# Start phase: a third modulation chunk loaded up front, with new ring arithmetic for the modulation pieces, and the position-bias row copy split by layer

A Trainium2 kernel in raw Bass, reviewed for correctness before it was run.

## The reference

~~~python
import jax, jax.numpy as jnp
from jax import lax
import numpy as np
D_MODEL = 2048
BATCH = 1
SEQ = 128
DEPTH = 2
DEC_BATCH = 1
DEC_SEQ = 128
PAST_LEN = 128
GRID_W = 64
HEAD_DIM = 128
H_A = 6
H_B = 6
KV_B = 2
REP_B = H_B // KV_B
G_C = 4
C_GROUP = 128
W_A = H_A * HEAD_DIM
W_B = H_B * HEAD_DIM
W_C = G_C * C_GROUP
MIX_WIDTH = W_A + W_B + W_C
NA_ROWS = 8
NA_COLS = 16
WIN = 128
BLK = 128
CHUNK = 128
D_FF = -(-8 * D_MODEL // (3 * 256)) * 256
N_MOD = 6
ROPE_BASE = 10000.0
NORM_EPS = 1e-6
ATTN_SCALE = HEAD_DIM ** -0.5
Q_A = 0
K_A = Q_A + W_A
V_A = K_A + W_A
Q_B = V_A + W_A
K_B = Q_B + W_B
V_B = K_B + KV_B * HEAD_DIM
U_C = V_B + KV_B * HEAD_DIM
V_C = U_C + W_C
IN_WIDTH = V_C + W_C
kernel_name = 'hybrid_prefix_diffusion_step'
def rms_norm(x, g):
    x32 = x.astype(jnp.float32)
    y = x32 * lax.rsqrt(jnp.mean(x32 * x32, axis=-1, keepdims=True) + NORM_EPS)
    return (y * g.astype(jnp.float32)).astype(x.dtype)
def layer_norm(x, g, b):
    x32 = x.astype(jnp.float32)
    mu = jnp.mean(x32, axis=-1, keepdims=True)
    xc = x32 - mu
    y = xc * lax.rsqrt(jnp.mean(xc * xc, axis=-1, keepdims=True) + NORM_EPS)
    return (y * g.astype(jnp.float32) + b.astype(jnp.float32)).astype(x.dtype)
def rope_1d(x, pos):
    half = x.shape[-1] // 2
    freqs = ROPE_BASE ** (-jnp.arange(half, dtype=jnp.float32) / half)
    ang = pos.astype(jnp.float32)[:, None] * freqs[None, :]
    cos, sin = jnp.cos(ang), jnp.sin(ang)
    x32 = x.astype(jnp.float32)
    x1, x2 = x32[..., :half], x32[..., half:]
    return jnp.concatenate([x1 * cos - x2 * sin, x1 * sin + x2 * cos], axis=-1).astype(x.dtype)
def axial_rope(x):
    n = x.shape[-2]
    t = jnp.arange(n)
    half = x.shape[-1] // 2
    return jnp.concatenate([rope_1d(x[..., :half], t // GRID_W),
                            rope_1d(x[..., half:], t % GRID_W)], axis=-1)
def modulation(cond, w_mod, b_mod):
    m = jax.nn.silu(cond) @ w_mod + b_mod
    return jnp.split(m[..., None, :], N_MOD, axis=-1)
def split_projection(h, w_in):
    z = h @ w_in
    b, L, _ = z.shape
    def heads(a, nh):
        return a.reshape(b, L, nh, HEAD_DIM).transpose(0, 2, 1, 3)
    q_a = heads(z[..., Q_A:K_A], H_A)
    k_a = heads(z[..., K_A:V_A], H_A)
    v_a = heads(z[..., V_A:Q_B], H_A)
    q_b = z[..., Q_B:K_B].reshape(b, L, KV_B, REP_B, HEAD_DIM).transpose(0, 2, 3, 1, 4)
    k_b = heads(z[..., K_B:V_B], KV_B)
    v_b = heads(z[..., V_B:U_C], KV_B)
    u_c = jax.nn.gelu(z[..., U_C:V_C])
    v_c = jax.nn.gelu(z[..., V_C:IN_WIDTH])
    return q_a, k_a, v_a, q_b, k_b, v_b, u_c, v_c
def merge_heads(o_a, o_b, o_c, w_out):
    b, _, L, _ = o_a.shape
    o_a = o_a.transpose(0, 2, 1, 3).reshape(b, L, W_A)
    o_b = o_b.transpose(0, 3, 1, 2, 4).reshape(b, L, W_B)
    return jnp.concatenate([o_a, o_b, o_c], axis=-1) @ w_out
def context_attention(q, k, v, sink):
    b, g, r, s, d = q.shape
    nq = s // BLK
    qb = jnp.moveaxis(q.reshape(b, g, r, nq, BLK, d), 3, 0)
    def block(qi):
        sc = jnp.einsum('bgrqd,bgkd->bgrqk', qi, k).astype(jnp.float32) * ATTN_SCALE
        if sink is not None:
            sk = jnp.broadcast_to(sink.astype(jnp.float32)[None, :, :, None, None], (b, g, r, BLK, 1))
            sc = jnp.concatenate([sc, sk], axis=-1)
        p = jax.nn.softmax(sc, axis=-1)[..., :s].astype(v.dtype)
        return jnp.einsum('bgrqk,bgkd->bgrqd', p, v)
    out = lax.map(block, qb)
    return jnp.moveaxis(out, 0, 3).reshape(b, g, r, s, d)
def neighbourhood_attention(q, k, v, ck, cv, rpb):
    b, h, n, d = q.shape
    rows = n // GRID_W
    kr = min(NA_ROWS, rows)
    r = jnp.arange(rows)
    row_idx = jnp.clip(r - kr // 2, 0, rows - kr)[:, None] + jnp.arange(kr)[None, :]
    col = jnp.arange(GRID_W)
    c0 = jnp.clip(col - NA_COLS // 2, 0, GRID_W - NA_COLS)
    col_ok = (col[None, :] >= c0[:, None]) & (col[None, :] < c0[:, None] + NA_COLS)
    idx_r = row_idx - r[:, None] + NA_ROWS - 1
    idx_c = jnp.clip(col[None, :] - col[:, None] + NA_COLS - 1, 0, 2 * NA_COLS - 2)
    bias = rpb[:, idx_r[:, None, :, None], idx_c[None, :, None, :]].astype(jnp.float32)
    q5 = q.reshape(b, h, rows, GRID_W, d)
    k_band = k.reshape(b, h, rows, GRID_W, d)[:, :, row_idx]
    v_band = v.reshape(b, h, rows, GRID_W, d)[:, :, row_idx]
    s_loc = jnp.einsum('bhrqd,bhrjkd->bhrqjk', q5, k_band).astype(jnp.float32) * ATTN_SCALE + bias[None]
    s_loc = jnp.where(col_ok[:, None, :], s_loc, -jnp.inf).reshape(b, h, rows, GRID_W, kr * GRID_W)
    s_ctx = jnp.einsum('bhrqd,bhsd->bhrqs', q5, ck).astype(jnp.float32) * ATTN_SCALE
    p = jax.nn.softmax(jnp.concatenate([s_loc, s_ctx], axis=-1), axis=-1).astype(v.dtype)
    p_loc = p[..., :kr * GRID_W].reshape(b, h, rows, GRID_W, kr, GRID_W)
    p_ctx = p[..., kr * GRID_W:]
    out = (jnp.einsum('bhrqjk,bhrjkd->bhrqd', p_loc, v_band)
           + jnp.einsum('bhrqs,bhsd->bhrqd', p_ctx, cv))
    return out.reshape(b, h, n, d)
def window_attention(q, k, v, ck, cv, sink):
    b, g, r, n, d = q.shape
    nb = n // BLK
    span = BLK + 2 * WIN
    pad = ((0, 0), (0, 0), (WIN, WIN), (0, 0))
    kp, vp = jnp.pad(k, pad), jnp.pad(v, pad)
    idx = (jnp.arange(nb) * BLK)[:, None] + jnp.arange(span)[None, :]
    kb, vb = kp[:, :, idx], vp[:, :, idx]
    qb = q.reshape(b, g, r, nb, BLK, d)
    qpos = jnp.arange(n).reshape(nb, BLK)
    kpos = idx - WIN
    ok = ((jnp.abs(qpos[:, :, None] - kpos[:, None, :]) <= WIN)
          & (kpos[:, None, :] >= 0) & (kpos[:, None, :] < n))
    s_loc = jnp.einsum('bgrnqd,bgnkd->bgrnqk', qb, kb).astype(jnp.float32) * ATTN_SCALE
    s_loc = jnp.where(ok, s_loc, -jnp.inf)
    s_ctx = jnp.einsum('bgrnqd,bgsd->bgrnqs', qb, ck).astype(jnp.float32) * ATTN_SCALE
    sk = jnp.broadcast_to(sink.astype(jnp.float32)[None, :, :, None, None, None], (b, g, r, nb, BLK, 1))
    p = jax.nn.softmax(jnp.concatenate([s_loc, s_ctx, sk], axis=-1), axis=-1).astype(v.dtype)
    sc = ck.shape[2]
    out = (jnp.einsum('bgrnqk,bgnkd->bgrnqd', p[..., :span], vb)
           + jnp.einsum('bgrnqs,bgsd->bgrnqd', p[..., span:span + sc], cv))
    return out.reshape(b, g, r, n, d)
def chunk_gmlp(u, v, w_s, b_s, ln_g, ln_b):
    b, L, _ = v.shape
    vn = layer_norm(v, ln_g, ln_b).reshape(b, L // CHUNK, CHUNK, G_C, C_GROUP)
    s = jnp.einsum('gpq,bnqgc->bnpgc', w_s, vn) + b_s.T[None, None, :, :, None]
    return u * s.reshape(b, L, W_C)
def ffn_sublayer(x, shift, scale, gate, g_pre, g_post, w_gate, w_up, w_down):
    h = rms_norm(x, g_pre) * (1 + scale) + shift
    f = (jax.nn.silu(h @ w_gate) * (h @ w_up)) @ w_down
    return x + gate * rms_norm(f, g_post)
def setup_inputs(seed: int = 0) -> dict:
    key = jax.random.key(seed)
    ks = jax.random.split(key, 26)
    def nrm(k, shape, s):
        return jax.random.normal(k, shape, jnp.float32) * s
    D = D_MODEL
    return {
        'x_prompt': nrm(ks[0], (BATCH, SEQ, D), 1.0),
        'x_sample': nrm(ks[1], (DEC_BATCH, DEC_SEQ, D), 1.0),
        'cache_a_k': nrm(ks[2], (DEC_BATCH, DEPTH, H_A, PAST_LEN, HEAD_DIM), 1.0),
        'cache_a_v': nrm(ks[3], (DEC_BATCH, DEPTH, H_A, PAST_LEN, HEAD_DIM), 1.0),
        'cache_b_k': nrm(ks[4], (DEC_BATCH, DEPTH, KV_B, PAST_LEN, HEAD_DIM), 1.0),
        'cache_b_v': nrm(ks[5], (DEC_BATCH, DEPTH, KV_B, PAST_LEN, HEAD_DIM), 1.0),
        'c': nrm(ks[6], (DEC_BATCH, D), 1.0),
        'c_ctx': nrm(ks[7], (D,), 1.0),
        'mod_w': nrm(ks[8], (DEPTH, D, N_MOD * D), 0.5 * D ** -0.5),
        'mod_b': nrm(ks[9], (DEPTH, N_MOD * D), 0.02),
        'norm_mix_pre': 1.0 + nrm(ks[10], (DEPTH, D), 0.05),
        'norm_mix_post': 1.0 + nrm(ks[11], (DEPTH, D), 0.05),
        'norm_ffn_pre': 1.0 + nrm(ks[12], (DEPTH, D), 0.05),
        'norm_ffn_post': 1.0 + nrm(ks[13], (DEPTH, D), 0.05),
        'w_in': nrm(ks[14], (DEPTH, D, IN_WIDTH), D ** -0.5),
        'w_out': nrm(ks[15], (DEPTH, MIX_WIDTH, D), MIX_WIDTH ** -0.5),
        'rpb_a': nrm(ks[16], (DEPTH, H_A, 2 * NA_ROWS - 1, 2 * NA_COLS - 1), 0.3),
        'sink_b': nrm(ks[17], (DEPTH, KV_B, REP_B), 1.0),
        'gmlp_ln_g': 1.0 + nrm(ks[18], (DEPTH, W_C), 0.05),
        'gmlp_ln_b': nrm(ks[19], (DEPTH, W_C), 0.02),
        'gmlp_w': nrm(ks[20], (DEPTH, G_C, CHUNK, CHUNK), CHUNK ** -0.5),
        'gmlp_b': 1.0 + nrm(ks[21], (DEPTH, G_C, CHUNK), 0.1),
        'w_gate': nrm(ks[22], (DEPTH, D, D_FF), D ** -0.5),
        'w_up': nrm(ks[23], (DEPTH, D, D_FF), D ** -0.5),
        'w_down': nrm(ks[24], (DEPTH, D_FF, D), D_FF ** -0.5),
    }
def reference(x_prompt, x_sample, cache_a_k, cache_a_v, cache_b_k, cache_b_v, c, c_ctx,
              mod_w, mod_b, norm_mix_pre, norm_mix_post, norm_ffn_pre, norm_ffn_post,
              w_in, w_out, rpb_a, sink_b, gmlp_ln_g, gmlp_ln_b, gmlp_w, gmlp_b,
              w_gate, w_up, w_down):
    xp = x_prompt
    ka_list, va_list, kb_list, vb_list = [], [], [], []
    for l in range(DEPTH):
        sm, cm, gm, sf, cf, gf = modulation(c_ctx, mod_w[l], mod_b[l])
        h = rms_norm(xp, norm_mix_pre[l]) * (1 + cm) + sm
        q_a, k_a, v_a, q_b, k_b, v_b, u_c, v_c = split_projection(h, w_in[l])
        o_a = context_attention(q_a[:, :, None], k_a, v_a, None)[:, :, 0]
        o_b = context_attention(q_b, k_b, v_b, sink_b[l])
        o_c = chunk_gmlp(u_c, v_c, gmlp_w[l], gmlp_b[l], gmlp_ln_g[l], gmlp_ln_b[l])
        xp = xp + gm * rms_norm(merge_heads(o_a, o_b, o_c, w_out[l]), norm_mix_post[l])
        xp = ffn_sublayer(xp, sf, cf, gf, norm_ffn_pre[l], norm_ffn_post[l], w_gate[l], w_up[l], w_down[l])
        ka_list.append(k_a)
        va_list.append(v_a)
        kb_list.append(k_b)
        vb_list.append(v_b)
    xs = x_sample
    for l in range(DEPTH):
        sm, cm, gm, sf, cf, gf = modulation(c, mod_w[l], mod_b[l])
        h = rms_norm(xs, norm_mix_pre[l]) * (1 + cm) + sm
        q_a, k_a, v_a, q_b, k_b, v_b, u_c, v_c = split_projection(h, w_in[l])
        o_a = neighbourhood_attention(q_a, k_a, v_a, cache_a_k[:, l], cache_a_v[:, l], rpb_a[l])
        o_b = window_attention(axial_rope(q_b), axial_rope(k_b), v_b,
                               cache_b_k[:, l], cache_b_v[:, l], sink_b[l])
        o_c = chunk_gmlp(u_c, v_c, gmlp_w[l], gmlp_b[l], gmlp_ln_g[l], gmlp_ln_b[l])
        xs = xs + gm * rms_norm(merge_heads(o_a, o_b, o_c, w_out[l]), norm_mix_post[l])
        xs = ffn_sublayer(xs, sf, cf, gf, norm_ffn_pre[l], norm_ffn_post[l], w_gate[l], w_up[l], w_down[l])
    new_a_k = jnp.stack(ka_list, axis=1)
    new_a_v = jnp.stack(va_list, axis=1)
    new_b_k = jnp.stack(kb_list, axis=1)
    new_b_v = jnp.stack(vb_list, axis=1)
    return (xp, xs, new_a_k, new_a_v, new_b_k, new_b_v)
_drawn_inputs = setup_inputs
def setup_inputs(seed=0):
    import zlib
    import numpy as np
    out = dict(_drawn_inputs(seed))
    spreads = {}
    factors = {'norm_mix_post': 2.707,
     'norm_ffn_post': 2.92,
     'rpb_a': 5.05,
     'sink_b': 8.0,
     'gmlp_ln_g': 4.256,
     'gmlp_ln_b': 8.0,
     'cache_b_k': 2.89}
    for name, (base, spread) in spreads.items():
        noise = np.random.default_rng([zlib.crc32(name.encode()), seed]).standard_normal(out[name].shape)
        drawn = base * np.exp(spread * noise) if base else spread * noise
        out[name] = __import__('jax').numpy.asarray(drawn.astype(out[name].dtype))
    for name, factor in factors.items():
        out[name] = (out[name] * factor).astype(out[name].dtype)
    return out
~~~

## The kernel before

This version passed the check below.

Parts that the change does not touch are left out, as marked.

~~~python
from contextlib import ExitStack
import numpy as np
import concourse.bass as bass
from concourse import mybir
F32 = mybir.dt.float32
F32R = mybir.dt.float32r
ALU = mybir.AluOpType
ACT = mybir.ActivationFunctionType
AX_X = mybir.AxisListType.X
P = 128
D = 2048
KD = D // P
DEPTH = 2
CH = 512
ND = D // CH
NH = 6
KVB = 2
GC = 4
W_IN = 4608
W_INC = W_IN // CH
Q_A, K_A, V_A, Q_B, K_B, V_B, U_C, V_C = 0, 768, 1536, 2304, 3072, 3328, 3584, 4096
FF = 5632
FFC = FF // CH
GROUPS = [(0, 4), (4, 4), (8, 3)]
NMODC = 6 * D // CH
SCALE = float(P) ** -0.5
EPS = 1e-6
NEG = -1e30
GRID = 64
KB = 2
UNIT = KD // KB
RING = 4
LEAD = 4
IN_ONE = {1: range(0, 4), 5: range(4, 8)}
IN_FIRST, IN_SECOND = {3: range(0, 4)}, {3: range(4, 8)}
LOAD_ONE = {0: [0], 1: [1], 2: [2], 3: [3], 4: [4], 5: [5], 6: [6], 7: [7]}
LOAD_FIRST, LOAD_SECOND = ({0: [j], 2: [j + 1], 4: [j + 2], 6: [j + 3]} for j in (0, 4))
MOD_INIT = 2 * ND
MOD_WIN = W_INC // 2
MOD_OUT = [ND, 0]
APART = 4
LAST_TURN, GATE_TURN = 2, 4
# ... lines 43 to 46 left out
TURN_AT = {((0,), 2): (2,), ((0,), 6): (3,), ((0,), 12): (4,), ((0,), 14): (5,), ((1,), 2): (6,), ((1,), 6): (7,)}
# ... lines 48 to 51 left out
OUT_MODS = [{q: (h // 2, range(4 * (h % 2), 4 * (h % 2) + 4)) for h, q in enumerate((3, 6, 9, 12, 16, 18, 21, 24))},
            {2: (-1, range(4, 8))}]
OUT_FETCH = [{q + 3 + h: (mi, js[2 * h:2 * h + 2]) for q, (mi, js) in mods.items() if q > 3 for h in range(2)}
             for mods in OUT_MODS]
OUT_ENDS = [{0: -1, 24: ND - 1}, {2: -1}]
EDGE_PIECE = [104, 368, 472]
EXTRA = {g + e: (edge, e) for edge, g in enumerate(EDGE_PIECE) for e in range(RING)}
def last_use(g):
    return g - RING if g - RING not in EXTRA else g - 2 * RING
MOD_PE = [2, 3, 4, 10]
MOD_DVE = [5, 6, 7, 8, 9, 11]
MPIECES = 2 * KD
FFN_PIECE = [104, 472]
DVE_SPAN = 252
# ... lines 66 to 73 left out
DVE_PIECES = {dve_piece_at(v, i): (v, i) for v in MOD_DVE for i in range(MPIECES)}
MOD_FETCH = {g - 3: e for g, e in DVE_PIECES.items()}
MOD_REDUCE = {dve_reduce_at(v): v for v in MOD_DVE}
MOD_TAIL = {dve_reduce_at(v) + 2: v for v in MOD_DVE}
MOD_ROW = {dve_reduce_at(v) + 3: v for v in MOD_DVE}
MOD_COLS = {dve_reduce_at(v) + (7 if v == 9 else 9): v for v in MOD_DVE}
def dve_op(v, i, s=0):
    return (MOD_DVE.index(v) * MPIECES + i) * 2 + s
APART_BURSTS = (2, 4)
ATT_BURST = [1, 0]
# ... lines 84 to 93 left out
    return MOD_INIT + ND * MOD_PE.index(v)
def ring_piece(m=None, j=0, v=None, i=0):
    if v is None:
        h = 2 * m + j // 4
        return (m * UNIT + j + MPIECES * sum(d < vector_of(m) for d in MOD_DVE)
                - 4 * sum(a < h for w in MOD_PE for a in apart_halves(w)))
    return MOD_INIT * UNIT + MPIECES * (v - 2) + i - 4 * sum(len(apart_halves(w)) for w in MOD_PE if w < v)
def pe_pieces():
    return [(m, j) for m in range(MOD_INIT + ND * len(MOD_PE)) for j in range(UNIT) if not apart(m, j)]
def vector_of(m):
    return 0 if m < MOD_INIT else MOD_PE[(m - MOD_INIT) // ND]
PE_AT = {ring_piece(m, j): m * UNIT + j for m, j in pe_pieces()}
BANKS = ["A0", "A1", "B0", "B1", "M", "X0", "X1", "T"]
def attention_steps():
    s = [("burst", 0), ("z",), ("gelu", 0), ("turn", 0, 1), ("turn", 0, 3), ("turn", 0, 0), ("turn", 0, 2), ("turn", 0, 4), ("gelu", 1)]
    s += [("turn_ck", 0), ("turn_ck", 1), ("score", 0), ("burst", 1), ("top", 0), ("exp", 0), ("bias",), ("sinks",), ("turn", 1, 2)]
    s += [("turn_ws",), ("score", 1), ("top", 1), ("turn", 1, 4), ("turn", 1, 1), ("turn", 1, 3), ("exp", 1), ("soft", 0)]
    s += [("turn", 1, 0), ("turn_p", 0), ("burst", 2), ("soft", 1), ("mix", 0), ("norm_v", 0), ("keep", 0), ("turn_p", 1)]
    s += [("score", 2), ("top", 2), ("burst", 3), ("mix", 1), ("keep", 1), ("exp", 2), ("score", 3), ("top", 3), ("soft", 2)]
    s += [("gate_c", 0), ("exp", 3), ("gate",), ("burst", 4), ("lift", 0), ("turn_p", 2), ("mix", 2), ("norm_v", 1), ("soft", 3)]
    s += [("burst", 5), ("turn_p", 3), ("turn_c", 0), ("keep", 2), ("keep_c", 0), ("gate_c", 1), ("mix", 3), ("lift", 1)]
    s += [("turn_c", 1), ("burst", 6), ("keep", 3), ("keep_c", 1)]
    return s
def att_burst(l, i):
    m, h = divmod(ATT_BURST[l] + i, 2)
    return m, range(4 * h, 4 * h + 4)
BANKS_OF = {"top": "score", "exp": "score", "keep": "mix", "lift": "gate_c", "keep_c": "turn_c"}
def mod_ends(m):
    return m < MOD_INIT or m % ND == ND - 1
def mod_tail_of(m):
    return m if m < MOD_INIT else vector_tail(vector_of(m))
def vector_tail(v):
    return MOD_INIT + v - 2
QUARTER = 2 * W_INC
def start_piece(q):
    n, r = divmod(q, QUARTER)
    return n, r // 2, 2 * n + r % 2
START_BURSTS = [QUARTER * n + r for n, rs in enumerate(((1, 4, 7, 10, 14), (1, 4, 7, 10, 13, 16), (1, 4, 7, 10, 13, 16), (1, 4, 7, 13)))
                for r in rs]
START_MOD = {g: (2 + i // 2, range(4 * (i % 2), 4 * (i % 2) + 4)) for i, g in enumerate(START_BURSTS)}
START_ENDS = {g: m for g, (m, js) in START_MOD.items() if js[0] and (m < MOD_INIT or m == MOD_INIT + ND - 1)}
ATT_PIECE = QUARTER * 3 + 8
START_FETCH = {g + 3 + h: (m, js[2 * h:2 * h + 2]) for g, (m, js) in START_MOD.items() for h in range(2)}
def start_chunk(m):
    return (m % 2) * ND + m // 2
def score_banks(n):
    return [range(0, 4), range(4, 6)] if n < 2 else [range(0, 2), range(2, 4), range(4, 6)]
class Plan:
    def __init__(self):
        self.unit, self.mod, self.use = 0, 0, dict.fromkeys(BANKS, 0)
        self.fills, self.fill = dict.fromkeys(BANKS, 0), {}
        self.at = {}
        self.turn_bank = 0
        self.acc_bank = 0
        self.mark(("init",))
        self.take("X0")
        self.mods(MOD_INIT)
        for l in range(DEPTH):
            self.pre(l, 0)
            self.mark((l, "win"))
# ... lines 154 to 222 left out
def build_program(nc, a):
    plan = Plan()
    TOTAL = plan.unit * UNIT
# ... lines 226 to 229 left out
    with ExitStack() as ctx:
        def sem(name):
            return ctx.enter_context(nc.semaphore(name))
        def sb(name, shape, dt=F32, at=ctx):
            return at.enter_context(nc.sbuf_tensor(name, shape, dt))
        bank = {b: ctx.enter_context(nc.psum_tensor(f"bank_{b}", [P, CH], F32)) for b in BANKS}
        sb("to_1024", [P, 224])
        raw = sb("raw", [P, RING, KB, CH])
        mraw = sb("mraw", [P, RING, KB, CH])
        whi = sb("whi", [P, RING, KB, CH], F32R)
        wlo = sb("wlo", [P, RING, KB, CH], F32R)
        x = sb("x", [P, 2, D])
        with ExitStack() as until_keep:
            spare = sb("spare", [P, KD, 2 * P], F32, until_keep)
        xt_hi = sb("xt_hi", [P, KD, 2 * P], F32R)
        with ExitStack() as until_mix:
            gate_ffn = sb("gate_ffn", [P, 2, D], F32, until_mix)
        xt_lo = sb("xt_lo", [P, KD, 2 * P], F32R)
        ffn = ExitStack()
# ... lines 249 to 261 left out
        ffn.close()
        gate_at = [gate_mix, gate_ffn]
        z = sb("z", [P, 2, W_IN])
        qkt = sb("qkt", [P, 20, P])
# ... lines 266 to 279 left out
        mrow = sb("mrow", [P, CH])
        modt = sb("modt", [P, DEPTH * NMODC * 8])
        shift = sb("shift", [P, KD, 2])
        scal = sb("scal", [P, KD, 2])
# ... lines 284 to 303 left out
        esink = sb("esink", [P, 4, NH])
        vstat = sb("vstat", [P, 2, 6])
        vmv = sb("vmv", [P, 2, 2])
        vrstd = sb("vrstd", [P, 2])
        PADW = 2 * GRID - 1
        rpb_pad = nc.dram_tensor("rpb_pad", [DEPTH * NH * 3, PADW], F32, kind="Internal").ap()
        rpb_rows = nc.dram_tensor("rpb_rows", [GRID, DEPTH * NH * 3, PADW], F32, kind="Internal").ap()
        gate_rows = nc.dram_tensor("gate_rows", [DEPTH * 2, 2 * KD, P], F32, kind="Internal").ap()
        filled = {b: sem(f"filled_{b}") for b in BANKS}
        freed = {b: sem(f"freed_{b}") for b in BANKS}
        raw_landed = [sem(f"raw_landed_{i}") for i in range(RING)]
        mraw_landed = [sem(f"mraw_landed_{i}") for i in range(RING)]
        first_landed = [sem(f"first_landed_{i}") for i in range(2 * UNIT - RING)]
        apart_landed = [sem(f"apart_landed_{i}") for i in range(4)]
        mod_used = sem("mod_used")
        acc_step = sem("acc_step")
        acc_read = sem("acc_read")
        ones_ready = sem("ones_ready")
        hi_ready = sem("hi_ready")
        lo_ready = sem("lo_ready")
        w_used = sem("w_used")
        half_done = sem("half_done")
        const_loaded = sem("const_loaded")
        x_loaded = sem("x_loaded")
        pad_cleared = sem("pad_cleared")
        pad_filled = sem("pad_filled")
        pad_copied = sem("pad_copied")
        att_loaded = sem("att_loaded")
        vrows_clear = sem("vrows_clear")
# ... lines 333 to 337 left out
        mrow_ready = sem("mrow_ready")
        xt_ready = sem("xt_ready")
        vec_ready = sem("vec_ready")
        sq_ready = sem("sq_ready")
# ... lines 342 to 362 left out
        def weights(g):
            if g not in EXTRA:
                return whi[:, g % RING], wlo[:, g % RING]
            edge, e = EXTRA[g]
            if edge % 2:
# ... lines 368 to 372 left out
            return places[e]
        def place_free(engine, g):
            if g in EXTRA:
                if EXTRA[g] in ((1, 2), (1, 3)):
                    engine.wait_ge(acc_read, MOD_DVE.index(8) + 1)
            elif g >= RING:
                engine.wait_ge(w_used, last_use(g) + 1)
        def vec(v, l):
            c = (v * DEPTH + l) * KD
            return vcols[:, c:c + KD].unsqueeze(2).broadcast_to([P, KD, 2])
        def mod_b(l, v):
            c = P * (1 + l) + v * KD
            return vcols[:, c:c + KD].unsqueeze(2).broadcast_to([P, KD, 2])
        def mod_t(l, v):
            c = (l * 6 + v) * KD * 2
            return modt[:, c:c + KD * 2].rearrange("p (t c) -> p t c", c=2)
        def mod_done(l, v):
            gv = l * 6 + v
            return (gv + 1) * ND if gv < 2 else vector_tail(gv) + 1
        def acc_of(v, h, s):
            if v == 9:
                t = (qkt[:, 0:8, :], qkt[:, 8:16, :], ckt[:], turned_b[:])[2 * h + s]
                return t.rearrange("p h c -> p (h c)")
            return acc[:, h, s, :]
        def mod_place(q):
            if not RING <= q < 2 * UNIT:
                return mraw[:, q % RING]
            i = q - RING
            if i >= 10:
                return (hid, sil)[i - 10][:]
            t = z[:, i // 4, i % 4 * KB * CH + 4 * P:][:, 0:KB * CH] if i < 8 else qkt[:, 8 * (i - 8):8 * (i - 7), :].rearrange(
                "p h c -> p (h c)")
            return t.rearrange("p (t n) -> p t n", t=KB)
        def apart_place(n, j):
            hi = spare[:].rearrange("p k t -> p (k t)")
            lo = gate_ffn[:].rearrange("p s d -> p (s d)")
            early = (hi, 6 * 2 * P), (lo, 6 * 2 * P)
            late = (z[:, 1, :], Q_A), (z[:, 1, :], Q_B)
            t, c = (((hi, 12 * 2 * P), (lo, 12 * 2 * P)) + (late if n else early))[j % 4]
            return t[:, c:c + KB * CH].rearrange("p (t n) -> p t n", t=KB)
        def mraw_ready(engine, q):
            if RING <= q < 2 * UNIT:
                engine.wait_ge(first_landed[q - RING], 16)
            else:
                engine.wait_ge(mraw_landed[q % RING], 16 * ((q - 2 * UNIT) // RING + 2 if q >= RING else 1))
        def xt_count(l, which):
            return 8 + 9 * (2 * l + which)
        def z_complete(engine, l):
            for b in ("A0", "A1", "B0", "B1"):
                engine.wait_ge(freed[b], plan.at[(l, "att")][2][b] + 1)
        def sq_count(l, which):
            return 8 + 16 * edge_of(l, which)
        def last_edge(l, which):
            return edge_of(l, which) == 2 * DEPTH - 1
        def vec_count(l, which):
            return 2 * l + which + ND
        N_CONST = 12
        N_ATT = 12
        block = ctx.enter_context(nc.Block())
        @block.sync
        def _(sp):
            def mod_room(q):
                q -= RING
                if q < 0:
                    return
                for v in MOD_DVE:
                    i = q - ring_piece(v=v)
                    if 0 <= i < MPIECES:
                        return sp.wait_ge(acc_step, dve_op(v, i, 1) + 1)
                sp.wait_ge(mod_used, PE_AT[q] + 1)
            def mod_piece(q, lv, k, n):
                src = a["mod_w"][lv, k * P:(k + 1) * P, n:n + KB * CH].rearrange("p (t n) -> p t n", n=CH)
                mod_room(q)
                sp.dma_start(mraw[:, q % RING], src).then_inc(mraw_landed[q % RING], 16)
            def apart_piece(m, j, k, col):
                l, n = apart(m, j)
                if n == 0:
                    sp.wait_ge(w_used, (plan.at[(l, "win")][0] + W_INC) * UNIT if l else QUARTER * ND)
# ... lines 451 to 457 left out
            def piece(u, ph, src):
                if not (isinstance(u, int) and u * UNIT + ph < RING):
                    sp.wait_ge(lo_ready, u * UNIT + (ph - RING + 1))
                sp.dma_start(raw[:, ph % RING], src.rearrange("(t p) n -> p t n", p=P)).then_inc(
                    raw_landed[ph % RING], 16)
                if u * UNIT + ph in MOD_FETCH:
                    v, i = MOD_FETCH[u * UNIT + ph]
                    mod_piece(ring_piece(v=v, i=i), v // 6, i % KD, v % 6 * D + i // KD * KB * CH)
            def chunk(u, w, row0, col, pieces=UNIT, ph=0):
                for j in range(pieces):
                    piece(u, ph + j, w[row0 + j * KB * P:row0 + (j + 1) * KB * P, bass.ds(col, CH)])
            def mod_chunk(m, l, js=range(UNIT), col=None):
                for j in js:
                    q = ring_piece(m, j)
                    if m < MOD_INIT:
                        src = a["mod_w"][l, j * KB * P:(j + 1) * KB * P, col * CH:(col + 1) * CH]
                        if q >= 2 * UNIT:
                            mod_room(q)
                        sp.dma_start(mod_place(q), src.rearrange("(t p) n -> p t n", p=P)).then_inc(
                            first_landed[q - RING] if RING <= q < 2 * UNIT else mraw_landed[q % RING], 16)
                    else:
                        lv, v = divmod(vector_of(m), 6)
                        if apart(m, j):
                            apart_piece(m, j, ND * (m % ND) + j // 2, v * D + j % 2 * KB * CH)
                            continue
                        mod_piece(q, lv, ND * (m % ND) + j // 2, v * D + j % 2 * KB * CH)
            def both(u, w, col, m=0, l=0, behind={}, js=range(UNIT)):
                for j in js:
                    piece(u, j, w[j * KB * P:(j + 1) * KB * P, bass.ds(col, CH)])
                    if j in behind:
                        mod_chunk(m, l, behind[j])
            def first_unit(u, w, col):
                both(u, w, col, js=range(LEAD))
            def both_rest(u, w, col, m, l):
                for j in range(LEAD):
                    mod_chunk(m, l, LOAD_FIRST.get(j, []))
                both(u, w, col, m, l, LOAD_FIRST, range(LEAD, UNIT))
            def start_load(q):
                _, c, j = start_piece(q)
                piece(0, q, a["w_in"][0, j * KB * P:(j + 1) * KB * P, c * CH:(c + 1) * CH])
            for m in range(2):
                mod_chunk(m, 0, range(UNIT), start_chunk(m))
                for q in range(1, LEAD) if m else range(1):
                    start_load(q)
            for q in range(LEAD, ND * QUARTER):
                start_load(q)
                if q in START_FETCH:
                    m, js = START_FETCH[q]
                    mod_chunk(m, 0, js, start_chunk(m))
            for q in range(ND * QUARTER, ND * QUARTER + LEAD + 1):
                if q in START_FETCH:
                    m, js = START_FETCH[q]
                    mod_chunk(m, 0, js)
            for l in range(DEPTH):
                if l:
                    u, _, _ = plan.at[(l, "win")]
                    w = a["w_in"][l]
# ... lines 515 to 519 left out
                for i in range(7):
                    if i == 1 - l:
                        first_unit(u, w, 0)
                    mi, js = att_burst(l, i)
                    mod_chunk(m - ND + mi, l, js)
                    if i == 3:
                        both(u, w, 0, js=range(LEAD, UNIT))
                mi, js = OUT_MODS[l][min(OUT_MODS[l])]
                mod_chunk(m + mi, l, js)
                for q in range(UNIT, ND * UNIT):
                    i, j = divmod(q, UNIT)
                    both(u + i, w, i * CH, js=[j])
                    if q in OUT_FETCH[l]:
                        mi, js = OUT_FETCH[l][q]
                        mod_chunk(m + mi, l, js)
                first_unit(plan.at[(l, "up", 0)][0], a["w_gate"][l], 0)
                for g, (c0, n) in enumerate(GROUPS):
# ... lines 537 to 546 left out
                    else:
                        for i in range(ND):
                            chunk(u, a["w_down"][l], c0 * CH, i * CH, 2 * n, 2 * n * i)
                if l + 1 < DEPTH:
                    first_unit(plan.at[(l + 1, "win")][0], a["w_in"][l + 1], 0)
            sp.wait_ge(kv_stored, 16 * 4 * DEPTH)
            for s in range(2):
                for n in range(ND):
                    c = slice(n * CH, (n + 1) * CH)
                    sp.wait_ge(x_new, 16 * DEPTH - 8 + ND * s + n + 1)
                    sp.dma_start(xout[s][:, c], x[:, s, c]).then_inc(x_stored, 16)
            sp.wait_ge(x_stored, 16 * 2 * ND)
        @block.gpsimd
        def _(pool):
            own = [0]
            def link(ins):
                own[0] += 1
                ins.then_inc(pool_own, 1)
                pool.wait_ge(pool_own, own[0])
            def load(dst, src, s):
                pool.dma_start(dst, src).then_inc(s, 16)
            pool.wait_ge(vrows_clear, 1)
            for v, name in enumerate(["norm_mix_pre", "norm_mix_post", "norm_ffn_pre", "norm_ffn_post"]):
                load(vrows[v * 32:v * 32 + 32, 0, :], a[name].rearrange("l (t p) -> (l t) p", p=P), const_loaded)
            for l in range(DEPTH):
                load(vrows[0:96, 1 + l, :], a["mod_b"][l].rearrange("(t p) -> t p", p=P), const_loaded)
            load(vrows[0:16, 3, :], a["c_ctx"].rearrange("(t p) -> t p", p=P), const_loaded)
            load(vrows[16:32, 3, :], a["c"][0].rearrange("(t p) -> t p", p=P), const_loaded)
            load(vrows[32:40, 3, :], a["gmlp_b"].rearrange("l g p -> (l g) p"), const_loaded)
            load(ident[:], a["c_ident"], const_loaded)
            load(rope[:], a["c_rope"].rearrange("p (a b) -> p a b", a=2), const_loaded)
            load(edge[:], a["c_edge"], const_loaded)
            for s in range(2):
                load(x[:, s, :], xin[s], x_loaded)
            def power(src, dst, s_in, n_in, s_out):
                pool.wait_ge(s_in, n_in)
                pool.tensor_tensor(dst, src, minus_half[:, 0:dst.shape[-1]], ALU.pow).then_inc(s_out, 1)
            def gate_store(l, which):
                i = 2 * l + which
                bk, n = plan.at[(l, "gate_use", which)]
                pool.wait_ge(freed[bk], n + 2)
                pool.dma_start(gate_rows[i], gate_t[:]).then_inc(gate_stored, 16)
                pool.wait_ge(gate_stored, 16 * (i + 1))
            def gate_load(l, which):
                rows = gate_rows[2 * l + which].rearrange("(s k) c -> s (k c)", s=2)
                for s in range(2):
                    load(gate_at[which][:, s, :], rows[s:s + 1, :].broadcast_to([P, D]), gate_loaded)
            def edge_powers(l, which):
                k = 1 + 4 * edge_of(l, which)
                if last_edge(l, which):
                    for s in range(2):
                        power(ms[:, s:s + 1], rstd[:, s:s + 1], ms_ready, k + s + 1, rstd_ready)
                    return
                for s in (0, 0, 1, 1):
                    k += 1
                    power(ms[:, s:s + 1], rstd[:, s:s + 1], ms_ready, k, rstd_ready)
            power(ms[:], rstd[:], ms_ready, 1, rstd_ready)
            pool.wait_ge(xt_ready, 2)
            load(rpb_pad, a["c_zero"], pad_cleared)
            pool.wait_ge(pad_cleared, 16)
            load(rpb_pad[:, GRID - 16:GRID + 15].rearrange("(g r) c -> g r c", r=3),
                 a["rpb_a"].rearrange("l h r c -> (l h) r c")[:, 6:9, :], pad_filled)
            pool.wait_ge(pad_filled, 16)
            load(rpb_rows, rpb_pad.unsqueeze(0).broadcast_to([GRID, DEPTH * NH * 3, PADW]), pad_copied)
            pool.wait_ge(pad_copied, 16)
            for l in range(DEPTH):
                pool.wait_ge(xt_ready, xt_count(l, 0))
                pool.wait_ge(w_used, (plan.at[(l, "win")][0] + 4) * UNIT if l else ATT_PIECE)
                load(ck[:, 0:NH, :], a["cache_a_k"][0, l].rearrange("h k d -> k h d"), att_loaded)
                load(ck[:, NH:, :], a["cache_b_k"][0, l].rearrange("h k d -> k h d"), att_loaded)
                load(cv[:, 0:NH, :], a["cache_a_v"][0, l].rearrange("h k d -> k h d"), att_loaded)
                load(cv[:, NH:, :], a["cache_b_v"][0, l].rearrange("h k d -> k h d"), att_loaded)
                load(ln_g[:], a["gmlp_ln_g"][l:l + 1, :].broadcast_to([P, CH]), att_loaded)
                load(ln_b, a["gmlp_ln_b"][l:l + 1, :].broadcast_to([P, CH]), att_loaded)
                load(ws, a["gmlp_w"][l].rearrange("g p q -> p g q"), att_loaded)
                load(sink[:], a["sink_b"][l:l + 1].rearrange("l g r -> l (g r)").broadcast_to([P, NH]), att_loaded)
                for qr in range(2):
                    for kr in range(2):
                        first = (l * NH * 3 + kr - qr + 1) * PADW + GRID - 1
                        src = bass.AP(rpb_rows.tensor, first,
                                      [[DEPTH * NH * 3 * PADW - 1, GRID], [3 * PADW, NH], [1, GRID]])
                        load(bias[qr * GRID:(qr + 1) * GRID, :, kr * GRID:(kr + 1) * GRID], src, att_loaded)
                z_complete(pool, l)
                zb = z[:, 1, Q_B:V_B].rearrange("p (h c) -> p h c", c=P)
                z5 = z[:, 1, Q_B:V_B].rearrange("p (h i c) -> p h i c", i=2, c=32)
                c5 = crossed.rearrange("p h c -> p (h c)").rearrange("p (h i c) -> p h i c", i=2, c=32)
                sn = rope[:, 1, :].rearrange("p (j i c) -> p j i c", j=2, i=2)
                pool.wait_ge(const_loaded, 16 * N_CONST)
                pool.tensor_tensor(turned_b[:], zb, rope[:, 0:1, :].broadcast_to([P, 8, P]), ALU.mult).then_inc(pool_own, 1)
                for i in range(2):
                    for j in range(2):
                        ins = pool.tensor_tensor(c5[:, j::2, i, :], z5[:, j::2, 1 - i, :],
                                                 sn[:, j:j + 1, i, :].broadcast_to([P, 8, 32]), ALU.mult)
                        ins.then_inc(pool_own, 1)
                own[0] += 5
                pool.wait_ge(pool_own, own[0])
                pool.tensor_tensor(turned_b[:], turned_b[:], crossed, ALU.add).then_inc(rope_ready, 1)
                for dst, col, n in ((a["out_2"], K_A, NH), (a["out_3"], V_A, NH), (a["out_4"], K_B, KVB), (a["out_5"], V_B, KVB)):
                    pool.dma_start(dst[0, l].rearrange("h t d -> t h d"),
                                   z[:, 0, col:col + n * P].rearrange("p (h c) -> p h c", c=P)).then_inc(kv_stored, 16)
                for s in range(2):
                    power(vmv[:, s, 1:2], vrstd[:, s:s + 1], vmv_ready, 2 * l + s + 1, vrstd_ready)
                gate_store(l, 0)
                pool.wait_ge(kv_stored, 16 * 4 * (l + 1))
                for step, banks in plan.at[(l, "attention")]:
                    if step in (("mix", 0), ("mix", 1)):
                        for b, i in banks:
                            pool.wait_ge(filled[b], plan.fill[(b, i)])
                    elif step == ("turn_c", 0):
                        pool.wait_ge(filled[banks[0][0]], plan.fill[banks[0]])
                gate_load(l, 0)
                edge_powers(l, 0)
                gate_store(l, 1)
                pool.wait_ge(w_used, plan.at[(l, "down", 2)][0] * UNIT)
                gate_load(l, 1)
                edge_powers(l, 1)
        @block.tensor
        def _(pe):
            def free(b, i):
                pe.wait_ge(freed[b], i + 1)
            def read(b, i):
                pe.wait_ge(freed[b], i + 2)
            def dense(u, pair, i, hi, lo, nk=KD, ph=0, ready=None, m=None, behind={}, first=0, last=0):
                free(pair + "0", i)
                free(pair + "1", i)
                n = nk // KB
                for js in (range(first), range(first, n - last), range(n - last, n)):
                    together = js.start == first and js.stop == n - last
                    for streams in [(0, 1)] if together else [(0,), (1,)]:
                        for j in js:
                            if streams[0] == 0:
                                pe.wait_ge(lo_ready, u * UNIT + (ph + j + 1))
                            for kb in range(KB):
                                k = j * KB + kb
                                if ready:
                                    ready(k, streams)
                                mm = products(pair, k, hi, lo, u * UNIT + ph + j, kb, nk, streams=streams)
                            if streams[-1] == 0:
                                if last and j == n - 1:
# ... lines 686 to 691 left out
            def dve_vector(g):
# ... lines 693 to 700 left out
                if g in MOD_TAIL:
                    vector_turn(vector_tail(MOD_TAIL[g]))
            def products(pair, k, hi, lo, g, kb, nk=KD, first=0, last=None, streams=(0, 1)):
                w_hi, w_lo = weights(g)
                for s in streams:
                    t = slice(s * P, (s + 1) * P)
                    for n, (xs, w) in enumerate([(lo, w_hi), (hi, w_lo), (hi, w_hi)]):
                        mm = pe.matmul(bank[f"{pair}{s}"][:], xs[:, k, t], w[:, kb, :],
                                       start=(k == first and n == 0),
                                       stop=(k == (nk - 1 if last is None else last) and n == 2))
                return mm
            def start():
# ... lines 713 to 718 left out
                for q in range(ND * QUARTER):
# ... lines 720 to 726 left out
                    if r == 0:
                        pe.wait_ge(xt_ready, 2 * (n + 1))
                    pe.wait_ge(lo_ready, q + 1)
                    for kb in range(KB):
                        mm = products(pair, j * KB + kb, xt_hi, xt_lo, q, kb, first=4 * n, last=4 * n + 3)
                    mm.then_inc(w_used, 1)
                    if q in START_MOD:
                        mod(*START_MOD[q])
                    if q - 2 in START_ENDS:
                        mod_tail(START_ENDS[q - 2])
# ... lines 737 to 751 left out
            def mod_quarter(m, js):
                for j in js[::2]:
# ... lines 754 to 760 left out
                    for c in range(ND):
                        w = apart_place(at[1], j + c // 2) if at else mraw[:, ring_piece(m, j + c // 2) % RING]
                        mm = pe.matmul(bank["M"][32 * c:32 * c + 32, :], cond[:, 2 * k:2 * k + 32], w[:, c % 2, :], start=(k == 0), stop=(k == KD - 1))
                        if c % 2:
# ... lines 765 to 786 left out
            def pre(l, which):
                done = xt_count(l, which) - 9
                def ready(k, streams):
# ... lines 790 to 792 left out
                    if streams == (0,) and k in (0, 2):
                        pe.wait_ge(xt_ready, done + 1 + k // 2)
                    elif k % 4 == 0:
                        pe.wait_ge(xt_ready, done + 2 + k // 4 + 4 * streams[0])
                b, i = "A0", plan.at[(l, "up", 0) if which else (l, "win")][2]["A0"]
                free(b, i)
# ... lines 799 to 960 left out
        def _(act):
            n_sq = [0]
            n_hi = [0]
            def split(u, ph):
                if past_end(u, ph):
                    return
                act.wait_ge(raw_landed[ph % RING], u * (16 * UNIT // RING) + 16 * (ph // RING + 1))
                place_free(act, u * UNIT + ph)
                act.copy(weights(u * UNIT + ph)[0], raw[:, ph % RING]).then_inc(hi_ready, 1)
                if u * UNIT + ph in MOD_ROW:
                    v = MOD_ROW[u * UNIT + ph]
# ... lines 972 to 992 left out
            def pre_scale(l, which, i):
# ... lines 994 to 999 left out
                if b > 1:
                    act.wait_ge(xt_ready, xt_count(l, which) - 8 + order.index((s, b - 2)) + 1)
                for t in range(4):
                    k = 4 * b + t
# ... lines 1004 to 1088 left out
            def attention(l):
                z_complete(act, l)
                for step, banks in plan.at[(l, "attention")]:
# ... lines 1092 to 1102 left out
                    elif kind == "exp":
# ... lines 1104 to 1115 left out
                        if ty:
                            ins = act.activation(esink[:, n, :], esink[:, n, :], ACT.Exp)
                        ins.then_inc(exp_ready, 1) if ty or n == 2 else exp_last(n)
                    elif kind == "turn_p":
                        for j, (b, i) in enumerate(banks):
# ... lines 1121 to 1211 left out
        def _(dve):
# ... lines 1213 to 1218 left out
            def split(u, ph):
# ... lines 1220 to 1224 left out
                hi, lo = weights(g)
                dve.tensor_tensor(lo, raw[:, ph % RING], hi.bitcast(F32), ALU.subtract).then_inc(lo_ready, 1)
                if g in MOD_COLS:
                    vector_cols(MOD_COLS[g])
# ... lines 1229 to 1257 left out
            def vector_cols(v):
# ... lines 1259 to 1261 left out
                dve.tensor_copy(dst, src).then_inc(freed["T"], 1)
            def mean_square(sums, n_sq, c=slice(0, 2)):
                dve.wait_ge(sq_ready, n_sq)
                link(dve.tensor_reduce(msum[:, c], sums[:, c], AX_X, ALU.add))
                dve.tensor_scalar(ms[:, c], msum[:, c], 1.0 / D, EPS, ALU.mult, ALU.add).then_inc(ms_ready, 1)
            def low(dst, src, hi, s_out):
                n_hi[0] += 1
                dve.wait_ge(hi_x, n_hi[0])
                dve.tensor_tensor(dst, src, hi.bitcast(F32), ALU.subtract).then_inc(s_out, 1)
            def norm_vectors(l, which, ks=slice(0, KD), m=None):
                v = 3 * which
                dve.wait_ge(freed["T"], (m or mod_done(l, v + 1)) + 1)
                link(dve.tensor_tensor(scal[:, ks], mod_t(l, v + 1)[:, ks], mod_b(l, v + 1)[:, ks], ALU.add))
                dve.tensor_tensor(shift[:, ks], mod_t(l, v)[:, ks], mod_b(l, v)[:, ks], ALU.add)
# ... lines 1276 to 1282 left out
            def pre_scale(l, which, i):
# ... lines 1284 to 1289 left out
                if b > 1:
                    dve.wait_ge(xt_ready, xt_count(l, which) - 8 + order.index((s, b - 2)) + 1)
                for t in range(4):
                    k = 4 * b + t
# ... lines 1294 to 1397 left out
            def read_out(u, col, pair, used=None):
                dve.wait_ge(w_used, used or u * UNIT + UNIT)
                for s in range(2):
                    dve.tensor_scalar(z[:, s, bass.ds(col, CH)], bank[f"{pair}{s}"][:], 1.0, None,
# ... lines 1402 to 1414 left out
            def gated(l, which, n, s=None, n_sq=None):
# ... lines 1416 to 1418 left out
                for i in range(2) if s is None else [s]:
                    dve.wait_ge(sq_ready, n_sq or sq_count(l, which) + 2 * n + i + 1)
                    if which:
                        ins = dve.tensor_tensor(f[:, i, c], f[:, i, c], gate_ffn[:, i, c], ALU.mult)
# ... lines 1423 to 1625 left out
_INS = ['x_prompt', 'x_sample', 'cache_a_k', 'cache_a_v', 'cache_b_k', 'cache_b_v', 'c', 'c_ctx', 'mod_w', 'mod_b',
        'norm_mix_pre', 'norm_mix_post', 'norm_ffn_pre', 'norm_ffn_post', 'w_in', 'w_out', 'rpb_a', 'sink_b',
        'gmlp_ln_g', 'gmlp_ln_b', 'gmlp_w', 'gmlp_b', 'w_gate', 'w_up', 'w_down']
_OUTS = [(1, 128, 2048), (1, 128, 2048), (1, 2, 6, 128, 128), (1, 2, 6, 128, 128), (1, 2, 2, 128, 128), (1, 2, 2, 128, 128)]
# ... lines 1630 to 1649 left out
def kernel(**inputs):
# ... lines 1651 to 1654 left out
    for name, v in [(n, inputs[n]) for n in _INS] + list(constants().items()):
        v = np.ascontiguousarray(v)
        arrays[f"in_{name}"] = v
        args[name] = nc.dram_tensor(f"in_{name}", v.shape, F32, kind="ExternalInput").ap()
    for i, shape in enumerate(_OUTS):
        args[f"out_{i}"] = nc.dram_tensor(f"out_{i}", shape, F32, kind="ExternalOutput").ap()
# ... lines 1661 to 1664 left out
~~~

## The change

The change fetches the whole third modulation chunk (pieces 16 to 23) before the stream of `w_in` pieces resumes, so the second quarter's shift is not held up by late loads. Pieces 16 to 19 take the second turn of the four `mraw` slots. Pieces 20 to 23 get private places in the memory of `xt_hi` and `xt_lo` that later quarters fill, with four more `first_landed` semaphores. The expansion of `rpb_pad` into `rpb_rows` is cut into one copy per layer, the first issued after the second quarter is ready and the second after layer 0's attention, to keep DMA traffic out of the opening.

~~~diff
--- before.py
+++ after.py
@@ -102,8 +102,16 @@
     return [(m, j) for m in range(MOD_INIT + ND * len(MOD_PE)) for j in range(UNIT) if not apart(m, j)]
 def vector_of(m):
     return 0 if m < MOD_INIT else MOD_PE[(m - MOD_INIT) // ND]
 PE_AT = {ring_piece(m, j): m * UNIT + j for m, j in pe_pieces()}
+N_AT_ONCE = 3 * UNIT
+def own_place(q):
+    return RING <= q < 2 * UNIT or 2 * UNIT + RING <= q < N_AT_ONCE
+def ring_turn(q):
+    return q if q < RING else q - (2 * UNIT - RING) if q < 2 * UNIT + RING else q - 2 * UNIT
+def ring_before(q):
+    n = ring_turn(q) - RING
+    return n if n < RING else n + (2 * UNIT - RING) if n < 2 * RING else n + 2 * UNIT
 BANKS = ["A0", "A1", "B0", "B1", "M", "X0", "X1", "T"]
 def attention_steps():
     s = [("burst", 0), ("z",), ("gelu", 0), ("turn", 0, 1), ("turn", 0, 3), ("turn", 0, 0), ("turn", 0, 2), ("turn", 0, 4), ("gelu", 1)]
     s += [("turn_ck", 0), ("turn_ck", 1), ("score", 0), ("burst", 1), ("top", 0), ("exp", 0), ("bias",), ("sinks",), ("turn", 1, 2)]
@@ -132,9 +140,9 @@
                 for r in rs]
 START_MOD = {g: (2 + i // 2, range(4 * (i % 2), 4 * (i % 2) + 4)) for i, g in enumerate(START_BURSTS)}
 START_ENDS = {g: m for g, (m, js) in START_MOD.items() if js[0] and (m < MOD_INIT or m == MOD_INIT + ND - 1)}
 ATT_PIECE = QUARTER * 3 + 8
-START_FETCH = {g + 3 + h: (m, js[2 * h:2 * h + 2]) for g, (m, js) in START_MOD.items() for h in range(2)}
+START_FETCH = {g + 3 + h: (m, js[2 * h:2 * h + 2]) for g, (m, js) in START_MOD.items() if m > 2 for h in range(2)}
 def start_chunk(m):
     return (m % 2) * ND + m // 2
 def score_banks(n):
     return [range(0, 4), range(4, 6)] if n < 2 else [range(0, 2), range(2, 4), range(4, 6)]
@@ -312,9 +320,9 @@
         filled = {b: sem(f"filled_{b}") for b in BANKS}
         freed = {b: sem(f"freed_{b}") for b in BANKS}
         raw_landed = [sem(f"raw_landed_{i}") for i in range(RING)]
         mraw_landed = [sem(f"mraw_landed_{i}") for i in range(RING)]
-        first_landed = [sem(f"first_landed_{i}") for i in range(2 * UNIT - RING)]
+        first_landed = [sem(f"first_landed_{i}") for i in range(2 * UNIT)]
         apart_landed = [sem(f"apart_landed_{i}") for i in range(4)]
         mod_used = sem("mod_used")
         acc_step = sem("acc_step")
         acc_read = sem("acc_read")
@@ -394,11 +402,16 @@
                 t = (qkt[:, 0:8, :], qkt[:, 8:16, :], ckt[:], turned_b[:])[2 * h + s]
                 return t.rearrange("p h c -> p (h c)")
             return acc[:, h, s, :]
         def mod_place(q):
-            if not RING <= q < 2 * UNIT:
+            if not own_place(q):
                 return mraw[:, q % RING]
             i = q - RING
+            if i >= 2 * UNIT:
+                hi = spare[:].rearrange("p k t -> p (k t)")
+                lo = gate_ffn[:].rearrange("p s d -> p (s d)")
+                t = (hi, lo)[i % 2][:, (4 + 4 * (i // 2 % 2)) * 2 * P:][:, 0:KB * CH]
+                return t.rearrange("p (t n) -> p t n", t=KB)
             if i >= 10:
                 return (hid, sil)[i - 10][:]
             t = z[:, i // 4, i % 4 * KB * CH + 4 * P:][:, 0:KB * CH] if i < 8 else qkt[:, 8 * (i - 8):8 * (i - 7), :].rearrange(
                 "p h c -> p (h c)")
@@ -410,12 +423,12 @@
             late = (z[:, 1, :], Q_A), (z[:, 1, :], Q_B)
             t, c = (((hi, 12 * 2 * P), (lo, 12 * 2 * P)) + (late if n else early))[j % 4]
             return t[:, c:c + KB * CH].rearrange("p (t n) -> p t n", t=KB)
         def mraw_ready(engine, q):
-            if RING <= q < 2 * UNIT:
-                engine.wait_ge(first_landed[q - RING], 16)
+            if own_place(q):
+                engine.wait_ge(first_landed[q - RING if q < 2 * UNIT else q - 2 * RING], 16)
             else:
-                engine.wait_ge(mraw_landed[q % RING], 16 * ((q - 2 * UNIT) // RING + 2 if q >= RING else 1))
+                engine.wait_ge(mraw_landed[q % RING], 16 * (ring_turn(q) // RING + 1))
         def xt_count(l, which):
             return 8 + 9 * (2 * l + which)
         def z_complete(engine, l):
             for b in ("A0", "A1", "B0", "B1"):
@@ -431,11 +444,11 @@
         block = ctx.enter_context(nc.Block())
         @block.sync
         def _(sp):
             def mod_room(q):
-                q -= RING
-                if q < 0:
+                if q < RING or own_place(q):
                     return
+                q = ring_before(q)
                 for v in MOD_DVE:
                     i = q - ring_piece(v=v)
                     if 0 <= i < MPIECES:
                         return sp.wait_ge(acc_step, dve_op(v, i, 1) + 1)
@@ -470,12 +483,12 @@
                 for j in js:
                     q = ring_piece(m, j)
                     if m < MOD_INIT:
                         src = a["mod_w"][l, j * KB * P:(j + 1) * KB * P, col * CH:(col + 1) * CH]
-                        if q >= 2 * UNIT:
-                            mod_room(q)
+                        mod_room(q)
                         sp.dma_start(mod_place(q), src.rearrange("(t p) n -> p t n", p=P)).then_inc(
-                            first_landed[q - RING] if RING <= q < 2 * UNIT else mraw_landed[q % RING], 16)
+                            first_landed[q - RING if q < 2 * UNIT else q - 2 * RING] if own_place(q)
+                            else mraw_landed[q % RING], 16)
                     else:
                         lv, v = divmod(vector_of(m), 6)
                         if apart(m, j):
                             apart_piece(m, j, ND * (m % ND) + j // 2, v * D + j % 2 * KB * CH)
@@ -498,8 +511,9 @@
             for m in range(2):
                 mod_chunk(m, 0, range(UNIT), start_chunk(m))
                 for q in range(1, LEAD) if m else range(1):
                     start_load(q)
+            mod_chunk(2, 0, range(UNIT), start_chunk(2))
             for q in range(LEAD, ND * QUARTER):
                 start_load(q)
                 if q in START_FETCH:
                     m, js = START_FETCH[q]
@@ -606,10 +620,13 @@
             pool.wait_ge(pad_cleared, 16)
             load(rpb_pad[:, GRID - 16:GRID + 15].rearrange("(g r) c -> g r c", r=3),
                  a["rpb_a"].rearrange("l h r c -> (l h) r c")[:, 6:9, :], pad_filled)
             pool.wait_ge(pad_filled, 16)
-            load(rpb_rows, rpb_pad.unsqueeze(0).broadcast_to([GRID, DEPTH * NH * 3, PADW]), pad_copied)
-            pool.wait_ge(pad_copied, 16)
+            def copy_rows(l):
+                rows = slice(l * NH * 3, (l + 1) * NH * 3)
+                load(rpb_rows[:, rows, :], rpb_pad[rows, :].unsqueeze(0).broadcast_to([GRID, NH * 3, PADW]), pad_copied)
+            pool.wait_ge(xt_ready, 4)
+            copy_rows(0)
             for l in range(DEPTH):
                 pool.wait_ge(xt_ready, xt_count(l, 0))
                 pool.wait_ge(w_used, (plan.at[(l, "win")][0] + 4) * UNIT if l else ATT_PIECE)
                 load(ck[:, 0:NH, :], a["cache_a_k"][0, l].rearrange("h k d -> k h d"), att_loaded)
@@ -619,8 +636,9 @@
                 load(ln_g[:], a["gmlp_ln_g"][l:l + 1, :].broadcast_to([P, CH]), att_loaded)
                 load(ln_b, a["gmlp_ln_b"][l:l + 1, :].broadcast_to([P, CH]), att_loaded)
                 load(ws, a["gmlp_w"][l].rearrange("g p q -> p g q"), att_loaded)
                 load(sink[:], a["sink_b"][l:l + 1].rearrange("l g r -> l (g r)").broadcast_to([P, NH]), att_loaded)
+                pool.wait_ge(pad_copied, 16 * (l + 1))
                 for qr in range(2):
                     for kr in range(2):
                         first = (l * NH * 3 + kr - qr + 1) * PADW + GRID - 1
                         src = bass.AP(rpb_rows.tensor, first,
@@ -656,8 +674,10 @@
                         pool.wait_ge(filled[banks[0][0]], plan.fill[banks[0]])
                 gate_load(l, 0)
                 edge_powers(l, 0)
                 gate_store(l, 1)
+                if l + 1 < DEPTH:
+                    copy_rows(l + 1)
                 pool.wait_ge(w_used, plan.at[(l, "down", 2)][0] * UNIT)
                 gate_load(l, 1)
                 edge_powers(l, 1)
         @block.tensor
~~~

## The check

The check is the build for the chip, then a run in the instruction-level simulator with its race detector on. The run must end, and the outputs must be finite and agree with the reference within bounds. The ways it can end:

A. it passes
B. a data race: two accesses to the same memory (SBUF, PSUM or DRAM) that nothing orders, a PSUM bank conflict among them
C. a semaphore race: a wait that different increments can meet, or an increment or clear that is not ordered with a wait and can change what the wait sees
D. deadlock or hang: instructions wait on each other for ever, whether the build finds the cycle, the simulator stops, or the run times out
E. NaN or inf turns up in an output or on the way
F. wrong values: finite, but they differ from the reference by more than the check allows
G. a read of memory that was never written or still holds another tile's data, or an access out of bounds
H. the build refuses the kernel: no space, an operand or instruction that the hardware rules do not allow, or a check of the builder such as low-precision accumulation
I. the chip stops the program with an error

## The review, before the run

**Private places for pieces 20 to 23 (least trusted).** In `mod_place`, i = 16..19 gives `spare` columns 1024..2047, `gate_ffn` 1024..2047, `spare` 2048..3071 and `gate_ffn` 2048..3071. `spare` is released just before `xt_hi` is allocated at the same size, and `gate_ffn` likewise before `xt_lo`. The pieces therefore lie over xt blocks k = 4..11.

- Quarter 0 matmuls read only k = 0..3 (`first=4 * n, last=4 * n + 3`).
- PE consumes chunk 2, js 4..7, at `START_MOD[4]`.
- Blocks 4..7 need the second shift and scale chunks, m = 2 and 3 (`start_chunk` gives 1 and 5). Chunk 3 is multiplied at g = 7 and 10, and its tail comes at q = 12.
- The writers of k = 4..7 wait for vectors made from that tail, so they follow the PE reads. Blocks 8..11 wait for m = 4 and 5, later still.
- Apart pieces reuse the region only after `w_used` reaches 72. The attention loads wait for `xt_ready` 8 and `ATT_PIECE`.

What stays unseen is whether an opening step, such as the square sums of `x`, uses this memory as scratch. The existing places in `z` skip the first `4 * P` columns, which suggests that the opening scratch is there. Nothing shown touches k = 4..11 that early.

**Ring arithmetic.** Slots are filled by q = 0..3, 16..19, then 24 onward.

- `ring_turn` maps 16→4, 19→7, 24→8, 28→12. `mraw_ready` then waits 16, 32, 48, 64, which is the number of fills times 16. The slot `q % RING` agrees with the turn.
- `ring_before` gives 16→0, 19→3, 24→16, 27→19, 28→24, and q−4 from there on. That is the previous occupant each time.
- `PE_AT` is the identity below 64, since neither the DVE term nor the apart term of `ring_piece` applies there. So q = 16 waits `mod_used` ≥ 1 and q = 24 waits ≥ 17.
- This relies on PE taking chunk 0 in piece order before chunk 1. The load order and the single `M` bank support that.

**Landing semaphores.** Pieces 4..15 use indices 0..11 and pieces 20..23 use `q - 2 * RING` = 12..15. The list now has 16 entries. Each gets one DMA and one wait for 16. The send side and `mraw_ready` use the same expression. An `mraw` slot's next DMA follows `mod_used` (`acc_step` after a DVE piece), which PE (or DVE) raises only after its landing wait, so two DMAs never share one count in flight.

**Deadlock on the sync queue.** The queue now waits for `mod_used` 1..4 before `start_load(4)`.

- Chunk 0 is fully loaded by then, as are chunk 1 and `w_in` pieces 0..3.
- PE needs chunks 0 and 1 before the first `xt_ready`, and no later `w_in` piece for that.
- Piece 4's split needs `w_used` 1, so it could not have run earlier anyway.
- Chunk 3 is fetched at q = 10, 11, 13 and 14. q = 24 needs `mod_used` 17, met after g = 1. q = 28 needs 25, met after g = 7, with loads already at 13.
- `if m > 2` drops exactly the four old fetches of chunk 2, so nothing is loaded twice.

**Bias rows.** `rpb_pad` has 36 rows, 18 per layer.

- The bias pattern starts at row `l * 18 + kr - qr + 1`, steps three rows over six heads, and reads columns 63−p+c, between 0 and 126. It stays in its own layer's slice.
- `pad_copied` is 16 then 32, and `wait_ge(pad_copied, 16 * (l + 1))` precedes the bias loads.
- `copy_rows(1)` is issued after pool has passed the layer 0 wait and the mix waits, so its increments cannot meet the earlier wait. It also writes rows that layer 0 does not read.
- The new `xt_ready` 4 wait comes before an existing wait for 8, so it adds no cycle.
- `att_loaded` still gets 12 loads per layer.

**Build and numerics.** Slices are 1024 F32 columns viewed as [128, 2, 512], the shape and form that `apart_place` already uses. Four more semaphores are a small addition. Matmul order and values are unchanged.

Chances: A 86, B 6, C 1, D 3, E 0.5, F 1.5, G 0.5, H 1, I 0.5.

Forecast: A

## The result

The version passed the check. It also gave the right result on a Trainium2 chip.

## Which parts matter

Each of these was run through the same check:

- the change without its part at lines 136 to 316 (from `START_FETCH = {g + 3 + h: (m, js[2 * h:2 * h + 2]) for g, (m, js) in S`) of the kernel before: was refused by the build ("IndexError: list index out of range /   line 1681, in kernel: build_program(nc, args) /   line 445, in build_program: @block.sync")
- the change without its part at lines 398 to 417 (from `if not RING <= q < 2 * UNIT:`) of the kernel before: failed with a data race ("RaceCondition: Single-core race (core 0) / WRITE(mraw) without proper synchronization with prior op WRITE(mraw) that updates mraw_landed_0 to 32, but this WRITE only waited on mraw_landed_0 >= 16. Both are SDMA packets (numbered per (queue, engine) ring, over the whole run, in the order their producers registered them): prior is packets on HWDGE queue of SP (qSPDynamicHW) engines 0,1,2,3,4,5,6,7,8,9,10,11,12,13,14,15 (#20 on engine 0); current is packets on HWDGE queue of SP (qSPDynamicHW) engines 0,1,2,3,4,5,6,7,8,9,10,11,12,13,14,15 (#24 on engine 0): ")

## Why

**Places of pieces 20 to 23.** The SP queue sends pieces 16 to 23 back to back through `mod_chunk(2, 0, range(UNIT), start_chunk(2))`. `mod_room` returns at once for 20 to 23 because `own_place(q)` is true, so only a separate place keeps them apart from 16 to 19.

The run without the part at lines 398 to 417 shows this. The old `mod_place` sends 20 to 23 to `mraw[:, q % RING]` while `mod_room` still treats them as private. The report names a write that moves `mraw_landed_0` to 32, followed by a write that "only waited on mraw_landed_0 >= 16".

Slot 0 is first filled by q = 0 and next by q = 16, so the earlier write is q = 16. Before q = 16 the queue sends 8 pieces of chunk 0, one start load, 8 pieces of chunk 1 and three start loads. That is 20 DMAs. Counting from zero, with one packet each on engine 0, q = 16 is #20 and q = 20 is #24, as reported. The value 16 is what the `mod_used` wait for q = 16 implies, since PE waits for the landing of q = 0 before using it.

**The memory under those places.** Pieces 20 to 23 lie in columns 1024 to 3071 of `spare` and `gate_ffn`, which are blocks k = 4 to 11 of `xt_hi` and `xt_lo`. Quarter 0 reads k = 0 to 3 (`first=4 * n, last=4 * n + 3`). PE takes these pieces in the burst at g = 4. Blocks 4 to 7 need the vectors of chunk 3, whose second burst is at g = 10 and whose tail comes at q = 12. `norm_vectors` waits on `freed["T"]`, so the overwriting follows the reads. Places over k = 0 to 3 would have lost that margin (not run).

**Landing semaphores.** Pieces 20 to 23 use `first_landed[q - 2 * RING]`, indices 12 to 15. The old list, `2 * UNIT - RING`, has 12 entries. The run without the part at lines 136 to 316 stopped in `@block.sync` with "list index out of range", as that count predicts. That part also holds `if m > 2`. Without it chunk 2 would be fetched a second time, but the build stopped before this could show.

**Counts on the ring.** Slot 0 is now filled by q = 0, 16, 24, 28. `ring_turn` gives 0, 4, 8, 12, so `mraw_ready` waits 16, 32, 48, 64. The old formula gives 64 for q = 24. PE would wait there at piece 24. The fourth fill is q = 28, later in the SP queue, and `mod_room(28)` waits for `mod_used` 25, which needs piece 24 to be used. That would deadlock (not run by itself; the run above reverts this line too but reports the race).

**Room on the ring.** `ring_before(24)` is 16, the true previous holder of slot 0. A value of 0 would have left q = 24 with a room wait of `mod_used` 1, which does not itself cover piece 16 (not run). Plain q − 4 would only wait longer, for 21, which is met after the burst at g = 4.

**Row copies.** Each layer's copy adds 16 to `pad_copied`, and `pool.wait_ge(pad_copied, 16 * (l + 1))` stands before that layer's bias loads. The two copies write disjoint row slices, and layer 1's copy is issued after layer 0's wait. A fixed 16 would not itself wait for layer 1's copy (not run).

**Not settled.** The ring functions, the moved fetch and the row copies were not removed one by one. They rest on the passing run and on the code. Whether opening scratch lies near k = 4 to 11 is not visible in the printed lines, but the race detector raised nothing.

## On a chip

A simulator pass is not a chip run. The Trainium skill's DMA page says up to 16 engines finish independently and that two DMAs in flight on one semaphore can satisfy a wait early; the private `first_landed` entries and the `mod_used` waits avoid that sharing. This version also gave the right result on a Trainium2 chip.

## The review in hindsight

The forecast was right. The deciding step was counting fills per slot with real numbers: "Slots are filled by q = 0..3, 16..19, then 24 onward", checked against `ring_turn`, `ring_before` and the landing waits.

Two of its points were later confirmed by runs. "The list now has 16 entries" is what the build error turns on. The separate place for 20 to 23 is what the race over `mraw` turns on.

The largest remaining doubt, scratch use in `spare` or `gate_ffn` during the opening, was named as unseen, and B got 6, the largest chance after A. The printed lines could not close it. No step of the review is contradicted by a run.

## What to carry to other kernels

When a buffer piece moves from a shared ring to a place and a landing semaphore of its own, let the place, the landing semaphore, the wait for landing and the wait for room all use the same test. Reverting the place and the landing wait while the room wait kept the new test gave a data race, and leaving the semaphore list short stopped the build. List the fills of one slot in order and check each wait value against that list, because after such a move "q minus ring size" need not be the previous holder, as q = 16 and q = 24 show here. Keep two DMAs that may be in flight together off one semaphore where a wait is to show that one of them alone has landed, as the Trainium skill's DMA page advises.
